# A change to a kernel

A Trainium2 kernel in raw Bass. Each change is traced through the code before it is run; then its result is given, and at the end why.

## The inputs

From the reference program:

~~~python
D_MODEL = 1024
BATCH = 1
SEQ = 2048
DEPTH = 1
HEAD_DIM = 64
ROPE_THETA = 10000.0
RMS_EPS = 1e-6
NEG_INF = -1e30
DIL_PAIRS = ((128, 1), (512, 4), (2048, 16))
DIL_HEADS = 4
DIL_TOTAL_HEADS = len(DIL_PAIRS) * DIL_HEADS
DIL_W = DIL_TOTAL_HEADS * HEAD_DIM
DIL_BLOCK = 64
SWA_Q_HEADS = 8
SWA_KV_HEADS = 2
SWA_WINDOW = 128
SWA_BLOCK = 128
SWA_QW = SWA_Q_HEADS * HEAD_DIM
SWA_KVW = SWA_KV_HEADS * HEAD_DIM
N_BRANCHES = 2
IN_SPLITS = tuple(int(v) for v in np.cumsum([DIL_W, DIL_W, DIL_W, SWA_QW, SWA_KVW, SWA_KVW, D_MODEL]))
IN_WIDTH = 3 * DIL_W + SWA_QW + 2 * SWA_KVW + N_BRANCHES * D_MODEL
MOE_GROUPS = 4
EXPERTS_PER_GROUP = 8
N_EXPERTS = MOE_GROUPS * EXPERTS_PER_GROUP
TOP_K = 2
D_EXPERT = 512
MOE_BLOCK = 128
N_MOD = 6
kernel_name = 'hybrid_dilated_swa_hmoe_adaln_encoder'
_drawn_inputs = setup_inputs
def setup_inputs(seed: int = 0) -> dict:
    key = jax.random.key(seed)
    ks = jax.random.split(key, 20)
    f32 = jnp.float32
    nrm = lambda k, shape, fan: jax.random.normal(k, shape, f32) * (fan ** -0.5)
    L, D = DEPTH, D_MODEL
    return {
        'x': jax.random.normal(ks[0], (BATCH, SEQ, D), f32),
        'c': jax.random.normal(ks[1], (BATCH, D), f32),
        'positions': jnp.broadcast_to(jnp.arange(SEQ, dtype=jnp.int32), (BATCH, SEQ)),
        'w_ada': nrm(ks[2], (L, D, N_MOD * D), D),
        'b_ada': 0.02 * jax.random.normal(ks[3], (L, N_MOD * D), f32),
        'g_mix': 1.0 + 0.05 * jax.random.normal(ks[4], (L, D), f32),
        'w_in': nrm(ks[5], (L, D, IN_WIDTH), D),
        'sink_logits': jax.random.normal(ks[6], (L, SWA_Q_HEADS), f32),
        'w_branch_a': nrm(ks[7], (L, DIL_HEADS * HEAD_DIM, D), DIL_HEADS * HEAD_DIM),
        'w_branch_b': nrm(ks[8], (L, SWA_QW, D), SWA_QW),
        'w_out': nrm(ks[9], (L, D, D), D),
        'g_ffn': 1.0 + 0.05 * jax.random.normal(ks[10], (L, D), f32),
        'w_group': nrm(ks[11], (L, D, MOE_GROUPS), D),
        'b_group': 0.01 * jax.random.normal(ks[12], (L, MOE_GROUPS), f32),
        'w_route': nrm(ks[13], (L, D, N_EXPERTS), D),
        'b_route': 0.01 * jax.random.normal(ks[14], (L, N_EXPERTS), f32),
        'w_expert_gate': nrm(ks[15], (L, N_EXPERTS, D, D_EXPERT), D),
        'w_expert_up': nrm(ks[16], (L, N_EXPERTS, D, D_EXPERT), D),
        'w_expert_down': nrm(ks[17], (L, N_EXPERTS, D_EXPERT, D), D_EXPERT),
        'g_final': 1.0 + 0.05 * jax.random.normal(ks[18], (D,), f32),
    }
def setup_inputs(seed=0):
    import zlib
    import numpy as np
    out = dict(_drawn_inputs(seed))
    spreads = {}
    factors = {'sink_logits': 8.0, 'b_group': 3.189, 'b_route': 3.824}
    for name, (base, spread) in spreads.items():
        noise = np.random.default_rng([zlib.crc32(name.encode()), seed]).standard_normal(out[name].shape)
        drawn = base * np.exp(spread * noise) if base else spread * noise
        out[name] = __import__('jax').numpy.asarray(drawn.astype(out[name].dtype))
    for name, factor in factors.items():
        out[name] = (out[name] * factor).astype(out[name].dtype)
    return out
~~~

## The kernel

This version passes the check below. Parts that the changes do not touch are left out, as marked.

~~~python
import numpy as np
import concourse.bass as bass
from concourse import mybir
from contextlib import ExitStack
F32 = mybir.dt.float32
F32R = mybir.dt.float32r
BF16 = mybir.dt.bfloat16
F16 = mybir.dt.float16
I32 = mybir.dt.int32
ALU = mybir.AluOpType
ACT = mybir.ActivationFunctionType
AX = mybir.AxisListType
ds = bass.ds
P = 128
SEQ = 2048
D = 1024
KD = D // P
TT = SEQ // P
HD = 64
# ... lines 20 to 23 left out
SCALE = HD ** -0.5
EPS = 1e-6
# ... lines 26 to 28 left out
E = 32
GROUPS = 4
PER_GROUP = E // GROUPS
DE = 512
KE = DE // P
BLK = 128
MAX_BLOCKS = SEQ * 2 // BLK + E
CHUNK = 512
PAD_ROWS = P
# ... lines 38 to 44 stand in the diff
EARLY, LATER = range(KD // 2), range(KD // 2, KD)
MOD_CHUNKS = N_MOD * D // CHUNK
MOD_HALVES = 2 * FIRST_MOD
WADA = 3
MOD_LOADS = (3, 3, 2, 0)
XBUF = 3
# ... lines 51 to 53 left out
OUT_LOADS = KD // 4
PASSES = 8
PASS_COLS = 384
TILES_PER_GROUP = 2 * TT
PIECE = PASS_COLS // 2
SWA_T0 = 3 * TILES_PER_GROUP
STEPS = 4 * TILES_PER_GROUP
# ... lines 61 to 63 left out
CHUNKS = SEQ // CHUNK
TILES = CHUNK // P
NJOBS = 6
def wait(eng, sem, n):
    if not (isinstance(n, int) and n <= 0):
        eng.wait_ge(sem, n)
class Chain:
    def __init__(self, eng, sem):
        self.eng, self.sem, self.n = eng, sem, 0
    def __call__(self, ins):
        ins.then_inc(self.sem, 1)
        self.n = self.n + 1
        return ins
    def join(self):
        wait(self.eng, self.sem, self.n)
def two_pi_parts():
    rest, parts = 2 * np.pi, []
    for bits in (8, 10, 24):
        scale = 2.0 ** (bits - 1 - np.floor(np.log2(rest)))
        parts.append(float(np.float32(np.floor(rest * scale) / scale)))
# ... lines 84 to 88 left out
def body(nc, A, out, ctx):
# ... lines 90 to 93 left out
    rows_d = dram("mod_rows", [N_MOD, D])
    mT_d = dram("mT_d", [P, KD, SEQ])
    x1_d = dram("x1_d", [SEQ, D])
    h2_d = dram("h2_d", [SEQ + PAD_ROWS // 2, D])
    y_d = dram("y_d", [2 * SEQ + PAD_ROWS, D])
    class Plan:
        def __init__(self, at):
            self.at = at
        def __call__(self, name, shape, dt=F32):
            size = int(np.prod(shape[1:])) * {F32: 4, F32R: 4, I32: 4, BF16: 2, F16: 2}[dt]
            t = nc.alloc_sbuf_tensor_at("sb_" + name, shape, dt, offset=self.at)
            self.at += (size + 31) // 32 * 32
            return t
# ... lines 107 to 196 left out
    tables = Plan(after_hT - KD * SEQ * 4)
    pair_w = tables("pair_w", [P, TT, 2])
# ... lines 199 to 210 left out
    m_in = [m5(f"m_in{c}", [P, KD, P]) for c in range(2)]
    m_hi = [m5(f"m_hi{c}", [P, KD, P], F32R) for c in range(2)]
    m_lo = [m5(f"m_lo{c}", [P, KD, P], F32R) for c in range(2)]
    x_in = [m5(f"x_in{c}", [P, D]) for c in range(2)]
    x1 = [m5(f"x1{c}", [P, D]) for c in range(2)]
    h2 = [m5(f"h2{c}", [P, D]) for c in range(2)]
    h2T = m5("h2T", [P, KD, P])
    sq2 = m5("sq2", [P, D])
    zero_rows = m5("zero_rows", [PAD_ROWS // 2, D])
    w_rt = m5("w_rt", [P, KD, GROUPS + E])
    st2 = m5("st2", [P, 8])
    assert m5.at <= nc.sbuf_usable_end
    m6 = Plan(tables.at + TT * (GROUPS + E) * 4)
# ... lines 224 to 265 left out
    m8 = Plan(tables.at)
    xg = m8("xg", [P, D])
    x_hiT = m8("x_hiT", [P, KD, P], F32R)
    x_loT = m8("x_loT", [P, KD, P], F32R)
    hg = m8("hg", [P, DE])
    h_hiT = m8("h_hiT", [P, KE, P], F32R)
    h_loT = m8("h_loT", [P, KE, P], F32R)
    y_sb = m8("y_sb", [P, D])
    gi = m8("gi", [P, 1], I32)
# ... lines 275 to 298 stand in the diff
    O_ps = ctx.enter_context(nc.psum_tensor("O_ps", [P, 512], F32))
    PS = [bank[0], bank[1], bank[2], S_ps[:, 0, :], S_ps[:, 1, :], E_ps[:, 0, :], E_ps[:, 1, :], O_ps]
    sems = {}
    def sem(name):
        if name not in sems:
            sems[name] = ctx.enter_context(nc.semaphore(name))
        return sems[name]
# ... lines 306 to 325 left out
    def units(g):
        return (0,) if g < 3 else (0, 1)
    def weight_row(n):
        return ((n // TT) % 2) * KD + (n % TT) // 2
    def gu_row(e, part, k):
        return ((e + 1) % 2 * 2 + part) * KD + k
# ... lines 332 to 337 stand in the diff
    def turn_bank(n):
        return PS[(0, 1, 3, 4, 5, 6, 7)[n % TURN_BANKS]][:]
    def late_piece(T):
        return T if isinstance(T, int) and 0 <= T < LATE else None
    def late_due(T, after):
        if isinstance(T, int) and T - after >= KD - 1 and (T - after) % KD == KD - 1 and (T - after) // KD < LATE_CHUNKS:
            return (T - after) // KD
        return None
    def schedule(eng, step):
# ... lines 347 to 349 left out
        def looped(g, first, last, loads):
            with eng.Fori(first // 2, last // 2) as i:
                for c in range(2):
                    step(2 * i + c, c, [g] * 5, loads)
        for g in range(4):
            T0 = g * TILES_PER_GROUP
            end = T0 + TILES_PER_GROUP - 2
# ... lines 357 to 360 left out
            elif g < 3:
                looped(g, T0 + 4, end, True)
            else:
                looped(g, T0 + 4, STEPS - TT - 2, True)
                straight(STEPS - TT - 2)
                straight(STEPS - TT - 1)
                looped(g, STEPS - TT, end, False)
            for T in range(end, T0 + TILES_PER_GROUP):
# ... lines 369 to 376 stand in the diff
    MERGE_STEP = {1: 0, 2: 1, 4: 2, 5: 3}
    JOB_STEP = 2
    def job_of(q, tile, rows):
        m = max(m for m, job in enumerate(JOBS) if any(t == tile and r == rows for t, r, _ in job))
        return NJOBS * q + m + 1
    def job_bank(q, m):
        return (2, 3, 6, 7, 2, 3)[m] if q == 0 else 4 * (m % 2) + 2
    @block.sync
    def _(sp):
# ... lines 386 to 388 left out
        def ada_half(n):
            j, h = n // 2, n % 2
            wait(sp, sem("mod_added"), (KD // 2) * (n - WADA + 1))
            sp.dma_start(wada[n % WADA][:], wv[:, h * (KD // 2):(h + 1) * (KD // 2), j * CHUNK:(j + 1) * CHUNK]).then_inc(sem(f"slot_in{n % WADA}"), 16)
        def x_in_round(q):
            wait(sp, sem("xT_done"), KD * (q - XBUF + 1))
            sp.dma_start(x_round[q % XBUF][:], xv[:, ROUND * q:ROUND * (q + 1), :]).then_inc(sem(f"x_in{q % 2}"), 16)
        def late_in(m):
            wait(sp, sem("late_added"), m - 1)
            j, k = FIRST_MOD + m // KD, m % KD
            sp.dma_start(late_w[m % 2][:].rearrange("p (a n) -> p a n", a=1), wv[:, k:k + 1, j * CHUNK:(j + 1) * CHUNK]).then_inc(sem(f"late_in{m % 2}"), 16)
        def late_offsets_in(i):
            wait(sp, sem("late_rows"), i)
            j = FIRST_MOD + i
            sp.dma_start(late_bias[:], A["b_ada"][0:1, j * CHUNK:(j + 1) * CHUNK]).then_inc(sem("g_in"), 16)
            if j // 2 == 4:
                sp.dma_start(late_gain[:], A["g_ffn"][0:1, (j % 2) * CHUNK:(j % 2 + 1) * CHUNK]).then_inc(sem("g_in"), 16)
# ... lines 406 to 409 left out
        def piece(n, c):
            if not isinstance(n, int) or n >= TT + 2:
                sp.wait_ge(sem("w_lo_ready"), n - 1)
            t = n % TT
            sp.dma_start(w_raw[c][:].rearrange("p (a b m) -> p a b m", a=1, b=1), wq[:, ds(n // TT, 1), ds(t // 2, 1), c * PIECE:(c + 1) * PIECE]).then_inc(sem(f"w_in{c}"), 16)
        sp.dma_start(c_col[:], A["c"].rearrange("a (k p) -> p (a k)", p=P), allow_slow_non_contiguous=True).then_inc(sem("c_in"), 16)
        sp.dma_start(bias_col[:], A["b_ada"][0:1, 0:2 * D].rearrange("a (j p) -> p (a j)", p=P), allow_slow_non_contiguous=True).then_inc(sem("g_in"), 16)
        sp.dma_start(gain_col[:], A["g_mix"][0:1, :].rearrange("a (j p) -> p (a j)", p=P), allow_slow_non_contiguous=True).then_inc(sem("g_in"), 16)
# ... lines 418 to 429 left out
        for h in range(2):
            rows = slice(h * (KD // 2), (h + 1) * (KD // 2))
            sp.dma_start(w_first[:, rows, :].rearrange("p (a k) m -> p a k m", a=1), wq[:, 0:1, rows, :]).then_inc(sem(f"w_in{h}"), 16)
# ... lines 433 to 437 left out
        def step(T, c, gs, loads):
# ... lines 439 to 445 left out
            if g is not None:
                S = T - 3
                s, t = (S // TT) % 2, tile_of(S)
                tok = first_token(g, t)
                for u in units(g):
# ... lines 451 to 459 left out
                    sp.dma_start(dst, src).then_inc(sem(f"o_out{1 - c}{u}"), 16)
# ... lines 461 to 463 left out
        for c in range(2):
            sp.wait_ge(sem(f"o_out{c}0"), 16 * STEPS // 2)
            sp.wait_ge(sem(f"o_out{c}1"), 16 * TILES_PER_GROUP // 2)
        gv = A["w_gb"]
        def gate_piece(tile, j, last_use):
            wait(sp, sem("g_lo_ready"), last_use)
            cols = slice(j * (GATE_COLS // 2), (j + 1) * (GATE_COLS // 2))
            sp.dma_start(g_raw[j][:], gv[ds(tile, 1), :, cols].rearrange("a p m -> (a p) m")).then_inc(sem(f"g_in{j}"), 16)
        odv = o_dil.rearrange("g (t p) m -> p t g m", p=P)
        obv = o_swa.rearrange("(t p) m -> p t m", p=P)
        def merge_in(j):
# ... lines 475 to 477 left out
            sp.dma_start(od[j % 2][:], odv[:, j]).then_inc(sem(f"od_in{j % 2}"), 16)
            sp.dma_start(ob[j % 2][:], obv[:, j]).then_inc(sem(f"od_in{j % 2}"), 16)
# ... lines 480 to 496 left out
        sp.wait_ge(sem("merged"), CHUNKS * KD)
        sp.wait_ge(sem("g_lo_ready"), 2 * CHUNKS * KD)
        def tile_in(t, c):
            sp.dma_start(m_in[c][:], mT_d[:, :, ds(t * P, P)]).then_inc(sem(f"m_in{c}"), 16)
            sp.dma_start(x_in[c][:], xv[:, ds(t, 1), :].rearrange("p a n -> p (a n)")).then_inc(sem(f"x_in{c}"), 16)
        for k in range(KD):
            wait(sp, sem("wo_lo_ready"), k - 3)
            sp.dma_start(wo_raw[k % 4][:], wov[:, k, :]).then_inc(sem(f"slot_in{k % 4}"), 16)
            if k == 0:
                for c in range(2):
                    sp.wait_ge(sem(f"mT_out{c}"), 16 * (CHUNKS * KD // 2 + 1))
                tile_in(0, 0)
            if k == 3:
                sp.wait_ge(sem("rows_out"), 16 * LATE_CHUNKS)
                for n, (t, row) in enumerate(((gt1b, 2), (A2b, 4), (B2b, 3))):
                    sp.dma_start(t[:], rows_d[row:row + 1, :].broadcast_to([P, D])).then_inc(sem("rows_in"), 16)
                sp.dma_start(w_rt[:], A["w_rt"].rearrange("(k p) n -> p k n", p=P)).then_inc(sem("rows_in"), 16)
                sp.wait_ge(sem("zero_rows"), 1)
                sp.dma_start(h2_d[SEQ:SEQ + PAD_ROWS // 2, :], zero_rows[:]).then_inc(sem("pads_out"), 16)
        def tile_out(t, c):
            sp.wait_ge(sem("h2_ready"), t + 1)
            sp.dma_start(x1_d[ds(t * P, P), :], x1[c][:]).then_inc(sem(f"x1_out{c}"), 16)
            sp.dma_start(h2_d[ds(t * P, P), :], h2[c][:]).then_inc(sem(f"x1_out{c}"), 16)
        tile_in(1, 1)
        with sp.Fori(0, TT // 2 - 1) as i:
# ... lines 522 to 532 left out
        sp.sem_inc(sem("h2_stored"), 1)
        sp.wait_ge(sem("logits_ready"), TT)
        sp.dma_start(r_bias[:], A["b_rt"][0:1, :].broadcast_to([P, GROUPS + E])).then_inc(sem("rows_in"), 16)
        wgu_v = A["w_gate_up"].rearrange("e (k p) n -> p e k n", p=P)
        wd_v = A["w_expert_down"].rearrange("a e (k p) n -> p (a e) k n", p=P)
        def gu_piece(e, k, slot):
            sp.dma_start(w_in[slot][:].rearrange("p (a n) -> p a n", a=1), wgu_v[:, ds(e, 1), k, :]).then_inc(sem(f"ring_in{slot}"), 16)
        def dn_piece(e, k, slot):
            sp.dma_start(w_in[slot][:].rearrange("p (a n) -> p a n", a=1), wd_v[:, ds(e, 1), k, :]).then_inc(sem(f"ring_in{slot}"), 16)
        for k in range(KD):
            slot = (k + 2 * RING - KD) % RING
            if k >= RING:
                sp.wait_ge(sem("gu_lo_ready"), k - RING + 1)
            gu_piece(0, k, slot)
        def expert_in(e):
            for j in range(PIECES):
                if j >= RING:
                    sp.wait_ge(sem("gu_lo_ready"), KD * (e + 1) + j - RING + 1)
                elif isinstance(e, int) and e == 0:
                    sp.wait_ge(sem("gu_lo_ready"), KD - RING + j + 1)
                elif j < RING - KE:
                    sp.wait_ge(sem("gu_lo_ready"), KD * e + RING + j + 1)
                else:
                    sp.wait_ge(sem("dn_lo_ready"), KE * e - RING + j + 1)
                if j < KD:
                    gu_piece(e + 1, j, j % RING)
                else:
                    dn_piece(e, j - KD, j % RING)
        expert_in(0)
        with sp.Fori(1, E - 1) as e:
            expert_in(e)
# ... lines 564 to 606 stand in the diff
        ch(nc.gpsimd.memset(ident[:], 0.0))
        ch(nc.gpsimd.memset(ones_col, 1.0))
        ch(nc.gpsimd.memset(eps_col, EPS))
        ch(nc.gpsimd.memset(half_pi, float(np.pi / 2)))
        ch.join()
        nc.gpsimd.affine_select(out=ident[:], in_=ident[:], compare_op=ALU.not_equal, fill=1.0, base=0,
# ... lines 613 to 646 left out
        def scale_rows(q):
            pool.wait_ge(sem("rstd"), q + 1)
            for r in POOL_ROWS[q]:
                row = x_round[q % XBUF][:, r, :]
                nc.gpsimd.tensor_scalar(row, row, rstd1[:, ROUND * q + r:ROUND * q + r + 1], None, ALU.mult).then_inc(sem("xn_pool"), 1)
# ... lines 652 to 655 left out
        for q in range(1, ROUNDS):
            scale_rows(q)
        pool.wait_ge(sem("sumsq"), TT)
# ... lines 659 to 674 left out
        def step(T, c, gs, loads):
            if gs[0] is not None:
                lower_tile(T + 1, 1 - c, gs[0])
            if loads and not (isinstance(T, int) and T + TT >= PASSES * TT):
# ... lines 679 to 685 left out
        with pool.Fori(0, CHUNKS * KD // 2) as i:
            for c in range(2):
                lower_gate(2 * i + c, c)
        def lower_tile_out(t, c):
            pool.wait_ge(sem("m_hi_ready"), t + 1)
            nc.gpsimd.tensor_tensor(m_lo[c][:], m_in[c][:], m_hi[c][:].bitcast(F32), ALU.subtract).then_inc(sem("m_lo_ready"), 1)
# ... lines 692 to 695 left out
        with pool.Fori(1, TT // 2) as i:
# ... lines 697 to 714 left out
        def gather_block(g):
            nc.gpsimd.tensor_copy(gi[:], gather_idx[:, ds(g, 1)]).then_inc(sem("gi_ready"), 1)
            pool.wait_ge(sem("gi_ready"), g + 1)
            pool.sem_inc(sem("row_dmas"), 1)
            nc.gpsimd.indirect_dma_start(xg[:], None, h2_d, bass.IndirectOffsetOnAxis(ap=gi[:, 0:1], axis=0)).then_inc(sem("xg_in"), 16)
        def scatter_block(g):
# ... lines 721 to 723 left out
            pool.sem_inc(sem("row_dmas"), 1)
            nc.gpsimd.indirect_dma_start(y_d, bass.IndirectOffsetOnAxis(ap=si[:, 0:1], axis=0), y_sb[:], None).then_inc(sem("y_out"), 16)
        pool.sem_inc(sem("y_free"), 1)
# ... lines 727 to 731 left out
        with pool.Fori(1, total) as g:
            pool.wait_ge(sem("xgT_done"), g + 2)
            gather_block(g + 2)
            scatter_block(g - 1)
            pool.wait_ge(sem("y_out"), 16 * g)
            pool.sem_inc(sem("y_free"), 1)
        scatter_block(total - 1)
# ... lines 739 to 744 stand in the diff
        nc.scalar.activation(c_sil[:], c_col[:], ACT.Silu).then_inc(sem("c_silu"), 1)
        def raise_tile(T, c, g):
            tok = first_token(g, tile_of(T))
            nc.scalar.activation(h_hi[c][:], hT[:, :, ds(tok, P, step=dilation(g))], ACT.Copy).then_inc(sem("h_hi_ready"), 1)
        def raise_piece(T, c):
            act.wait_ge(sem(f"w_in{c}"), 16 * (T // 2 + 2))
# ... lines 751 to 753 left out
            nc.scalar.activation(w_hi[:, ds(k, 1), c * PIECE:(c + 1) * PIECE], raw, ACT.Copy).then_inc(sem("w_hi_ready"), 1)
        def squares(q):
            act.wait_ge(sem(f"x_in{q % 2}"), 16 * (q // 2 + 1))
            for r in range(ROUND):
                t = ROUND * q + r
                wait(act, sem("sumsq"), t)
                nc.scalar.activation(sq1[:], x_round[q % XBUF][:, r, :], ACT.Square, accum_out=ssq1[:, t:t + 1]).then_inc(sem("sumsq"), 1)
            act.wait_ge(sem("sumsq"), ROUND * (q + 1))
            at = slice(ROUND * q, ROUND * (q + 1))
            nc.scalar.activation(rms1[:, at], ssq1[:, at], ACT.Sqrt, bias=eps_col, scale=1.0 / D).then_inc(sem("rms"), 1)
        def scale_rows(q):
            act.wait_ge(sem("rstd"), q + 1)
            for r in range(ROUND):
                if r not in POOL_ROWS[q]:
                    row = x_round[q % XBUF][:, r, :]
                    nc.scalar.activation(row, row, ACT.Copy, scale=rstd1[:, ROUND * q + r:ROUND * q + r + 1]).then_inc(sem("xn_act"), 1)
        def take_blocks(q):
            act.wait_ge(sem("columns"), 1)
            for k in range(1, KD, 2):
                act.wait_ge(sem("xT_done"), KD * q + k + 1)
                nc.scalar.activation(hT[:, k, q * CHUNK:(q + 1) * CHUNK], turn_bank(KD * q + k), ACT.Identity, bias=B1[:, k:k + 1], scale=A1[:, k:k + 1]).then_inc(sem("h_all_act"), 1)
        def raise_first(i):
            act.wait_ge(sem(f"w_in{i // 2}"), 16)
            rows = slice(2 * i, 2 * i + 2)
            nc.scalar.activation(w_hi[:, rows, :], w_first[:, rows, :], ACT.Copy).then_inc(sem("w_hi_ready"), 4)
# ... lines 779 to 787 left out
        nc.scalar.activation(cos_t[:], turn[:], ACT.Sin, bias=half_pi, scale=-1.0).then_inc(sem("angles_ready"), 1)
# ... lines 789 to 802 left out
        def take_projection(T, c, g):
            act.wait_ge(sem("proj_done"), T + 1)
            wait(act, sem("rot_done"), T)
# ... lines 806 to 815 left out
        def step(T, c, gs, loads):
# ... lines 817 to 821 left out
            def probs_T(u):
# ... lines 823 to 828 left out
                nc.scalar.activation(eT[:, :, 0:w], src, ACT.Copy).then_inc(sem("eT_ready"), 1)
            def exponentials(u):
# ... lines 831 to 833 left out
                row = o_row[c][u]
                for h in range(2):
                    last = nc.scalar.activation(e_sb[u][:, h, 0:w], e_sb[u][:, h, 0:w], ACT.Exp, bias=row[:, h, HD:HD + 1],
                                                scale=SCALE, accum_out=row[:, h, HD + 1:HD + 2])
# ... lines 838 to 894 left out
        for q in range(CHUNKS):
            more = q + 1 < CHUNKS
            for n in range(KD):
# ... lines 898 to 913 left out
                act.dma_start(mT_d[:, n:n + 1, q * CHUNK:(q + 1) * CHUNK], mg[c][:].rearrange("p (a s) -> p a s", a=1)).then_inc(sem(f"mT_out{c}"), 16)
        def high_out(k):
            act.wait_ge(sem(f"slot_in{k % 4}"), 16 * (MOD_LOADS[k % 4] + k // 4 + 1))
            nc.scalar.activation(wo_hi[:, k, :], wo_raw[k % 4][:], ACT.Copy).then_inc(sem("wo_hi_ready"), 1)
        high_out(0)
        def high_tile(t, c, i):
            act.wait_ge(sem(f"m_in{c}"), 16 * (i + 1))
            wait(act, sem("y_done"), t - 1)
            nc.scalar.activation(m_hi[c][:], m_in[c][:], ACT.Copy).then_inc(sem("m_hi_ready"), 1)
        def norm_tile(t, c):
            act.wait_ge(sem("x1_ready"), t + 1)
            nc.scalar.activation(sq2[:], x1[c][:], ACT.Square, accum_out=st2[:, 0:1]).then_inc(sem("sumsq"), 1)
            act.wait_ge(sem("meansq"), t + 1)
            nc.scalar.activation(st2[:, 2:3], st2[:, 1:2], ACT.Sqrt).then_inc(sem("rms"), 1)
# ... lines 928 to 947 left out
        with act.Fori(1, TT // 2 - 1) as i:
# ... lines 949 to 954 left out
        def gate_up_high(e, k, slot, count):
            act.wait_ge(sem(f"ring_in{slot}"), count)
            nc.scalar.activation(gu[:, ds(gu_row(e, 0, k), 1), :], w_in[slot][:].rearrange("p (a n) -> p a n", a=1), ACT.Copy).then_inc(sem("gu_hi_ready"), 1)
        def next_expert_high(g, e, pieces):
            wait(act, sem("gu_done"), g)
            for j in pieces:
                gate_up_high(e + 1, j, j % RING, ring_count(e, j))
        def down_high(g, e, extra=0):
            wait(act, sem("down_done"), g)
            for k in range(KE):
                slot = (KD + k) % RING
                act.wait_ge(sem(f"ring_in{slot}"), ring_count(e, KD + k) - extra)
                nc.scalar.activation(dn_hi[:, k, :], w_in[slot][:], ACT.Copy).then_inc(sem("dn_hi_ready"), 1)
        def rows_T(g):
            act.wait_ge(sem("xgT_done"), g + 1)
            if not isinstance(g, int) or g > 0:
                act.wait_ge(sem("gu_done"), g)
            for j in range(2):
                last = nc.scalar.activation(x_hiT[:, 4 * j:4 * j + 4, :], PS[2 + j][:].rearrange("p (k s) -> p k s", k=4), ACT.Copy)
            last.then_inc(sem("xT_high"), 1)
        def rows_out(g):
            act.wait_ge(sem("down_done"), g + 1)
            act.wait_ge(sem("y_free"), g + 1)
            for j in range(2):
                last = nc.scalar.activation(y_sb[:, j * 512:(j + 1) * 512], PS[4 + j][:], ACT.Copy)
            last.then_inc(sem("y_ready"), 1)
        def block_head(g):
            act.wait_ge(sem("gu_done"), g + 1)
            wait(act, sem("hT_done"), g)
            nc.scalar.activation(hg[:], PS[0][:], ACT.Silu).then_inc(sem("silu_done"), 1)
            rows_T(g + 1)
        def block_tail(g):
            if not isinstance(g, int):
                rows_out(g - 1)
            act.wait_ge(sem("hT_done"), g + 1)
            nc.scalar.activation(h_hiT[:], PS[6][:].rearrange("p (k s) -> p k s", k=KE), ACT.Copy).then_inc(sem("hT_high"), 1)
        for k in range(KD):
            slot = (k + 2 * RING - KD) % RING
            gate_up_high(0, k, slot, 16 * (k // RING + 1))
        act.sem_inc(sem("y_ready"), 1)
# ... lines 995 to 1001 left out
        with act.Fori(1, total) as g:
            e = act.value_load(expert_of[0:1, ds(g, 1)], min_val=0, max_val=E - 1)
            e_was = act.value_load(expert_of[0:1, ds(g - 1, 1)], min_val=0, max_val=E - 1)
            with act.If(e_was < e):
                with act.If(e < E - 1):
                    next_expert_high(g, e, EARLY)
                    block_head(g)
                    next_expert_high(g, e, LATER)
# ... lines 1010 to 1015 stand in the diff
            with act.Else():
# ... lines 1017 to 1051 stand in the diff
        link = lambda ins: (ch(ins), ch.join())
        def add_chunk(j):
            for k in range(KD):
                n, m = 2 * j + k // (KD // 2), KD * j + k
                if k % (KD // 2) == 0:
                    dve.wait_ge(sem(f"slot_in{n % WADA}"), 16 * (n // WADA + 1))
                wait(dve, sem("mod_added"), m)
                acc, w, by = mod_sum[j % 2][:], wada[n % WADA][:, k % (KD // 2), :], c_sil[:, k:k + 1]
                if k == 0:
                    wait(dve, sem("mod_mm"), j - 1)
                    ins = nc.vector.tensor_scalar(acc, w, by, None, ALU.mult)
                else:
                    ins = nc.vector.scalar_tensor_tensor(acc, w, by, acc, ALU.mult, ALU.add)
                ins.then_inc(sem("mod_added"), 1)
        def take_columns():
            dve.wait_ge(sem("mod_mm"), FIRST_MOD)
            dve.wait_ge(sem("g_in"), 32)
# ... lines 1069 to 1071 left out
            dve.sem_inc(sem("columns"), 1)
        def row_stats(q):
            dve.wait_ge(sem("rms"), q + 1)
            at = slice(ROUND * q, ROUND * (q + 1))
            nc.vector.reciprocal(rstd1[:, at], rms1[:, at]).then_inc(sem("rstd"), 1)
# ... lines 1077 to 1090 left out
        dve.sem_inc(sem("turned"), 1)
# ... lines 1092 to 1107 left out
        def rotary(S, g):
            row = tile_of(S) + (0 if g == 3 else TT * g)
            nh = 4 if g < 3 else 5
            dve.wait_ge(sem("proj_evicted"), S + 1)
            wait(dve, sem("qkT_done"), S)
            cos_b = cos_t[:, ds(row, 1), :].broadcast_to([P, 2 * nh, HALF])
            sin_b = sin_t[:, ds(row, 1), :].broadcast_to([P, nh, HALF])
# ... lines 1115 to 1122 left out
        def late_add(m):
            i, k = m // KD, m % KD
            dve.wait_ge(sem(f"late_in{m % 2}"), 16 * (m // 2 + 1))
            wait(dve, sem("late_added"), m)
            acc, w, by = late_sum[i % 2][:], late_w[m % 2][:], c_sil[:, k:k + 1]
            if k == 0:
                wait(dve, sem("late_mm"), i - 1)
                ins = nc.vector.tensor_scalar(acc, w, by, None, ALU.mult)
            else:
                ins = nc.vector.scalar_tensor_tensor(acc, w, by, acc, ALU.mult, ALU.add)
            ins.then_inc(sem("late_added"), 1)
        def late_take(i):
            j = FIRST_MOD + i
            dve.wait_ge(sem("late_mm"), i + 1)
            dve.wait_ge(sem("g_in"), 32 + 16 * (i + 1) + 16 * min(max(j - 7, 0), 2))
            wait(dve, sem("rows_out"), 16 * i)
            ins = nc.vector.tensor_tensor(late_row[:], PS[4][0:1, :], late_bias[:], ALU.add)
            if j // 2 == 4:
                link(ins)
                ins = nc.vector.scalar_tensor_tensor(late_row[:], late_row[:], 1.0, late_gain[:], ALU.add, ALU.mult)
            ins.then_inc(sem("late_rows"), 1)
        def step(T, c, gs, loads):
            g1, g2, g3 = gs[2], gs[3], gs[4]
            if g1 is not None:
                S = T - 1
# ... lines 1148 to 1166 left out
            for u in (0, 1):
                if g2 is not None and u in units(g2):
                    S = T - 2
# ... lines 1170 to 1195 left out
                if g3 is not None and u in units(g3):
                    S = T - 3
                    n = unit(g3, S, u)
                    row = o_row[1 - c][u]
# ... lines 1200 to 1214 left out
        def lower_chunk(q, k, cc):
            dve.wait_ge(sem("x_hi_ready"), KD * q + k + 1)
            at = (slice(None), ds(k, 1), ds(q * CHUNK, CHUNK))
# ... lines 1218 to 1243 left out
        def lower_rows(q):
            for b in range(3):
                dve.wait_ge(sem("o_hi_ready"), 3 * q + b + 1)
                at = (slice(None), slice(2 * b, 2 * b + 2), slice(None))
# ... lines 1248 to 1254 left out
        for q in range(CHUNKS):
            more = q + 1 < CHUNKS
# ... lines 1257 to 1273 left out
        dve.wait_ge(sem("rows_in"), 64)
# ... lines 1275 to 1283 left out
            dve.wait_ge(sem("sumsq"), 1 * TT + t + 1)
            nc.vector.tensor_scalar(st2[:, 1:2], st2[:, 0:1], 1.0 / D, EPS, ALU.mult, ALU.add).then_inc(sem("meansq"), 1)
            dve.wait_ge(sem("rms"), ROUNDS + t + 1)
            nc.vector.reciprocal(st2[:, 3:4], st2[:, 2:3]).then_inc(sem("rstd"), 1)
            dve.wait_ge(sem("rstd"), ROUNDS + t + 1)
# ... lines 1289 to 1302 left out
        dve.wait_ge(sem("rows_in"), 80)
# ... lines 1304 to 1363 left out
        def wide_rows(row, n):
            return row[:].rearrange("p (a n) -> p a n", a=1).broadcast_to([P, TT, n])
# ... lines 1366 to 1378 left out
        dve.sem_inc(sem("tables_ready"), 1)
        def gate_up_low(e, k, slot, count):
            dve.wait_ge(sem("gu_hi_ready"), count)
            raw = w_in[slot][:].rearrange("p (a n) -> p a n", a=1)
            nc.vector.tensor_tensor(gu[:, ds(gu_row(e, 1, k), 1), :], raw, gu[:, ds(gu_row(e, 0, k), 1), :].bitcast(F32), ALU.subtract).then_inc(sem("gu_lo_ready"), 1)
        def next_expert_low(e, pieces):
            for j in pieces:
                gate_up_low(e + 1, j, j % RING, KD * (e + 1) + j + 1)
        def down_low(e):
            for k in range(KE):
                dve.wait_ge(sem("dn_hi_ready"), KE * e + k + 1)
                nc.vector.tensor_tensor(dn_lo[:, k, :], w_in[(KD + k) % RING][:], dn_hi[:, k, :].bitcast(F32), ALU.subtract).then_inc(sem("dn_lo_ready"), 1)
# ... lines 1391 to 1402 left out
        for k in range(KD):
            gate_up_low(0, k, (k + 2 * RING - KD) % RING, k + 1)
# ... lines 1405 to 1411 left out
        with dve.Fori(1, total) as g:
# ... lines 1413 to 1418 left out
                    next_expert_low(e, LATER)
                with dve.Else():
                    block_head(g)
                block_tail(g)
                down_low(e)
            with dve.Else():
# ... lines 1425 to 1474 stand in the diff
        pe.wait_ge(sem("c_silu"), 1)
        def mod_columns(j):
            pe.wait_ge(sem("mod_added"), KD * (j + 1))
            for c in range(CHUNK // P):
                last = nc.tensor.matmul(bank[2][:, 4 * j + c:4 * j + c + 1], mod_sum[j % 2][:, c * P:(c + 1) * P], ones_col, start=True, stop=True)
            last.then_inc(sem("mod_mm"), 1)
# ... lines 1481 to 1495 left out
        for q in range(1, ROUNDS):
# ... lines 1497 to 1499 left out
        def project(T, c, g, ks):
            row = ((T // TT) % 2) * KD
            for k in ks:
                for a, (x, w) in enumerate(((h_hi, w_hi), (h_hi, w_lo), (h_lo, w_hi))):
                    last = nc.tensor.matmul(bank[c][:, 0:PASS_COLS].rearrange("p (a m) -> p a m", a=1), x[c][:, k, :], w[:, ds(row + k, 1), :], start=(k == 0 and a == 0), stop=(k == KD - 1 and a == 2))
            if ks[-1] == KD - 1:
                last.then_inc(sem("proj_done"), 1)
        def step(T, c, gs, loads):
            g, g1, g2, g3 = gs[1], gs[2], gs[3], gs[4]
            if g is not None:
                pe.wait_ge(sem("h_lo_ready"), T + 1)
                pe.wait_ge(sem("w_lo_ready"), TT * (T // TT) + TT)
                wait(pe, sem("proj_evicted"), T - 1)
                project(T, c, g, (0, 1, 2, 3))
            if late_due(T, 2) is not None:
                i = late_due(T, 2)
                pe.wait_ge(sem("late_added"), KD * (i + 1))
                wait(pe, sem("late_rows"), i)
# ... lines 1518 to 1531 left out
            two = (g2 == 3 or g3 == 3)
            for u in (0, 1):
# ... lines 1534 to 1541 left out
                if g2 is not None and u in units(g2):
                    S = T - 2
# ... lines 1544 to 1548 left out
                    wait(pe, sem("masked"), n)
# ... lines 1550 to 1561 left out
                if g3 is not None and u in units(g3):
                    S = T - 3
                    n = unit(g3, S, u)
                    pe.wait_ge(sem("eT_ready"), n + 1)
                    wait(pe, sem("o_done"), n)
# ... lines 1567 to 1575 left out
        pe.sem_inc(sem("gates_done"), 2)
# ... lines 1577 to 1658 left out
        pe.wait_ge(sem("rows_in"), 64)
# ... lines 1660 to 1702 left out
            last.then_inc(sem("gu_done"), 1)
# ... lines 1704 to 1770 left out
~~~

## The check

Each version is built for the chip and then run in the instruction-level simulator with its race detector on. The run must end, and the outputs must be finite and agree with the reference within bounds. A version can fail by a data race, a semaphore race, a deadlock, NaN or inf, wrong values, a read of memory that it has not written, or a refusal by the build. The simulator fills memory that was never written with NaN and refuses most reads of bytes that still belong to an earlier tile.

## Change 1, to the kernel above

~~~diff
--- before.py
+++ after.py
@@ -38,7 +38,8 @@
 ROUND = 4
 ROUNDS = SEQ // P // ROUND
 FIRST_MOD = 4
-LAG = ROUND + 1
+PAIRS = TT // 2
+W_LOADS = 1 + 7 * 16 // 2
 RING = 6
 PIECES = KD + KE
 assert PIECES == 2 * RING
@@ -275,24 +276,29 @@
     si = m8("si", [P, 1], I32)
     dn_hi = m8("dn_hi", [P, KE, D], F32R)
     dn_lo = m8("dn_lo", [P, KE, D], F32R)
+    gu_at = m8.at
     gu = m8("gu", [P, 4 * KD, 2 * DE], F32R)
     assert m8.at - 2 * KD * 2 * DE * 4 >= m6.at
     ring_at = m8.at
     w_in = [m8(f"w_in{s}", [P, 2 * DE]) for s in range(RING)]
     assert m8.at <= nc.sbuf_usable_end, (m8.at, nc.sbuf_usable_end)
-    m9 = Plan(tables.at)
-    yp = [m9(f"yp{r}", [P, 2, D]) for r in range(ROUND)]
-    acc = m9("acc", [P, 2 * ROUND, D])
-    sq3 = m9("sq3", [P, D])
-    ssq3 = m9("ssq3", [P, ROUND])
-    ms3 = m9("ms3", [P, ROUND])
-    rms3 = m9("rms3", [P, ROUND])
-    rstd3 = m9("rstd3", [P, ROUND])
-    assert m9.at <= ring_at
+    assert E % 2 == 0 and 2 * KD == TT and 2 * DE == D
+    xl = Plan(gu_at + TT * D * 4)("xl", [P, TT, D])
     early = Plan(ring_at)
     gt2b = early("gt2b", [P, D])
     gfb = early("gfb", [P, D])
-    xl = [early(f"xl{r}", [P, D]) for r in range(ROUND)]
+    m9 = Plan(tables.at)
+    front = (6, 8, 2)
+    yp = [m9(f"yp{t}", [P, 2, D]) for t in range(front[0])]
+    sq3 = m9("sq3", [P, D])
+    ssq3 = m9("ssq3", [P, TT])
+    ms3 = m9("ms3", [P, TT])
+    rms3 = m9("rms3", [P, TT])
+    rstd3 = m9("rstd3", [P, TT])
+    assert m9.at <= gu_at
+    for place, n in ((Plan(gu_at), front[1]), (early, front[2])):
+        yp += [place(f"yp{len(yp) + i}", [P, 2, D]) for i in range(n)]
+    assert len(yp) == TT and early.at <= nc.sbuf_usable_end
     bank = [ctx.enter_context(nc.psum_tensor(f"bank{i}", [P, 512], F32)) for i in range(3)]
     S_ps = ctx.enter_context(nc.psum_tensor("S_ps", [P, 2, 512], F32))
     E_ps = ctx.enter_context(nc.psum_tensor("E_ps", [P, 2, 512], F32))
@@ -332,6 +338,15 @@
     def ring_count(e, j):
         first = 2 if j % RING >= 2 * RING - KD else 1
         return 16 * (first + 2 * e + j // RING + 1)
+    ring_loads = lambda slot: ring_count(E - 2, slot + RING) // 16 + (slot >= 2)
+    Y_IN = [(f"ring_in{s}", 16 * (ring_loads(s) + 1)) for s in range(RING)]
+    Y_IN += [(f"x_in{c}", 16 * (ROUNDS // 2 + TT // 2 + 1)) for c in range(2)]
+    Y_IN += [(f"od_in{c}", 16 * (TT + 1)) for c in range(2)]
+    Y_IN += [(f"mT_out{c}", 16 * (CHUNKS * KD // 2 + 2)) for c in range(2)]
+    Y_IN += [(f"w_in{c}", 16 * (W_LOADS + 1)) for c in range(2)]
+    Y_IN += [(f"o_out{c}1", 16 * (TILES_PER_GROUP // 2 + 1)) for c in range(2)]
+    X1_IN = [(f"m_in{c}", 16 * (TT // 2 + 1)) for c in range(2)] + [(f"g_in{c}", 16 * (CHUNKS * KD + 1)) for c in range(2)]
+    assert len(Y_IN) == TT
     def group_of(T):
         return min(max(T, 0) // TILES_PER_GROUP, 3)
     TURN_BANKS = 7
@@ -369,8 +384,6 @@
                 straight(T)
         for T in range(STEPS, STEPS + 3):
             straight(T)
-    def acc_row(t):
-        return acc[:, ds(t % (2 * ROUND), 1), :].rearrange("p a n -> p (a n)")
     JOBS = ([(0, "b", k) for k in range(4)], [(u, "a", k) for k in range(2) for u in range(2)], [(1, "b", k) for k in range(4)],
             [(2, "b", k) for k in range(4)], [(u, "a", k) for k in range(2) for u in (2, 3)], [(3, "b", k) for k in range(4)])
     assert len(JOBS) == NJOBS
@@ -564,43 +577,22 @@
         for k in range(KE):
             sp.wait_ge(sem("dn_lo_ready"), KE * (E - 2) + k + 1)
             dn_piece(E - 1, k, (KD + k) % RING)
+        sp.wait_ge(sem("half_free"), 1)
+        x1v = x1_d.rearrange("(t p) n -> p t n", p=P)
+        for r in range(4):
+            sp.dma_start(xl[:, 4 * r:4 * r + 4, :], x1v[:, 4 * r:4 * r + 4]).then_inc(sem(X1_IN[r][0]), 16)
         sp.wait_ge(sem("dn_lo_ready"), KE * E)
         for t, row in ((gt2b, rows_d[5:6, :]), (gfb, A["g_final"].rearrange("(a n) -> a n", a=1))):
             sp.dma_start(t[:], row.broadcast_to([P, D])).then_inc(sem("rows_in"), 16)
         yv = y_d[0:2 * SEQ, :].rearrange("(t p two) n -> p t two n", p=P, two=2)
-        x1v = x1_d.rearrange("(t p) n -> p t n", p=P)
         ov = out.rearrange("a (t p) n -> p (a t) n", p=P)
-        def x1_in(t, r):
-            sp.dma_start(xl[r][:], x1v[:, ds(t, 1)].rearrange("p a n -> p (a n)")).then_inc(sem(f"slot_in{r}"), 16)
-        def outputs_in(t, r):
-            sp.dma_start(yp[r][:], yv[:, ds(t, 1)].rearrange("p a two n -> p (a two) n")).then_inc(sem(f"slot_in{r}"), 16)
-        def last_out(t, r):
+        sp.wait_ge(sem("experts_done"), 1)
+        for t in range(TT):
+            sp.dma_start(yp[t][:], yv[:, t]).then_inc(sem(Y_IN[t][0]), 16)
+        for t in range(TT):
             sp.wait_ge(sem("out_ready"), t + 1)
-            sp.dma_start(ov[:, ds(t, 1), :].rearrange("p a n -> p (a n)"), acc_row(t)).then_inc(sem(f"out_stored{r}"), 16)
-        for r in range(ROUND):
-            sp.sem_inc(sem(f"out_stored{r}"), 16)
-            x1_in(r, r)
-        sp.wait_ge(sem("experts_done"), 1)
-        for r in range(ROUND):
-            outputs_in(r, r)
-        def last_round(q, more):
-            for r in range(ROUND):
-                t = ROUND * q + r
-                if more:
-                    sp.wait_ge(sem("acc_ready"), t + 1)
-                    outputs_in(t + ROUND, r)
-                    x1_in(t + ROUND, r)
-                if not isinstance(t, int) or t >= LAG:
-                    last_out(t - LAG, (r - LAG) % ROUND)
-        last_round(0, True)
-        last_round(1, True)
-        with sp.Fori(2, TT // ROUND - 1) as q:
-            last_round(q, True)
-        last_round(TT // ROUND - 1, False)
-        for t in range(TT - LAG, TT):
-            last_out(t, t % ROUND)
-        for r in range(ROUND):
-            sp.wait_ge(sem(f"out_stored{r}"), 16 * (TT // ROUND + 1))
+            sp.dma_start(ov[:, t, :], yp[t][:, 0, :]).then_inc(sem("out_stored"), 16)
+        sp.wait_ge(sem("out_stored"), 16 * TT)
     @block.gpsimd
     def _(pool):
         ch = Chain(pool, sem("pool_chain"))
@@ -739,6 +731,10 @@
         pool.wait_ge(sem("y_out"), 16 * total)
         pool.wait_ge(sem("xg_in"), 16 * (total + 2))
         pool.sem_inc(sem("experts_done"), 1)
+        pool.wait_ge(sem("rows_in"), 112)
+        for t in range(TT):
+            pool.wait_ge(sem("mixed"), t + 1)
+            nc.gpsimd.tensor_tensor(yp[t][:, 0, :], yp[t][:, 0, :], gt2b[:], ALU.mult).then_inc(sem("gated_rows"), 1)
     @block.scalar
     def _(act):
         act.wait_ge(sem("c_in"), 16)
@@ -1010,6 +1006,8 @@
                     block_tail(g)
                     down_high(g, e)
                 with act.Else():
+                    act.wait_ge(sem("gu_done"), g)
+                    act.sem_inc(sem("half_free"), 1)
                     block_head(g)
                     block_tail(g)
                     down_high(g, e, 16)
@@ -1017,35 +1015,23 @@
                 block_head(g)
                 block_tail(g)
         rows_out(total - 1)
-        def weigh(q, r):
-            t = ROUND * q + r
-            act.wait_ge(sem(f"slot_in{r}"), 16 * (MOD_LOADS[r] + OUT_LOADS) + 32 * (q + 1))
-            wait(act, sem(f"out_stored{r}"), 16 * q)
-            act.sem_inc(sem("last_waits"), 1)
-            w0 = pair_w[:, ds(t, 1), 0:1].rearrange("p a b -> p (a b)")
-            nc.scalar.activation(acc_row(t), yp[r][:, 0, :], ACT.Copy, scale=w0).then_inc(sem("first_weighed"), 1)
-        def roots(q):
-            act.wait_ge(sem("meansq"), TT + q + 1)
-            nc.scalar.activation(rms3[:], ms3[:], ACT.Sqrt).then_inc(sem("rms"), 1)
-        def last_round(q, more):
-            for r in range(ROUND):
-                if r < ROUND - 1:
-                    weigh(q, r + 1)
-                elif more:
-                    weigh(q + 1, 0)
-                if r == 0 and not (isinstance(q, int) and q == 0):
-                    roots(q - 1)
-                t = ROUND * q + r
-                wait(act, sem("sumsq"), 2 * TT + t)
-                act.wait_ge(sem("acc_ready"), t + 1)
-                act.sem_inc(sem("last_waits"), 1)
-                nc.scalar.activation(sq3[:], acc_row(t), ACT.Square, accum_out=ssq3[:, r:r + 1]).then_inc(sem("sumsq"), 1)
-        weigh(0, 0)
-        last_round(0, True)
-        with act.Fori(1, TT // ROUND - 1) as q:
-            last_round(q, True)
-        last_round(TT // ROUND - 1, False)
-        roots(TT // ROUND - 1)
+        def weigh(t):
+            act.wait_ge(sem(Y_IN[t][0]), Y_IN[t][1])
+            nc.scalar.activation(yp[t][:, 0, :], yp[t][:, 0, :], ACT.Copy, scale=pair_w[:, t, 0:1]).then_inc(sem("first_weighed"), 1)
+        def squares_of(t):
+            act.wait_ge(sem("acc_ready"), t + 1)
+            wait(act, sem("sumsq"), 2 * TT + t)
+            nc.scalar.activation(sq3[:], yp[t][:, 0, :], ACT.Square, accum_out=ssq3[:, t:t + 1]).then_inc(sem("sumsq"), 1)
+        def roots(r):
+            act.wait_ge(sem("meansq"), ROUNDS + TT + r + 1)
+            nc.scalar.activation(rms3[:, 2 * r:2 * r + 2], ms3[:, 2 * r:2 * r + 2], ACT.Sqrt).then_inc(sem("rms"), 1)
+        for t in range(TT + 4):
+            if t < TT:
+                weigh(t)
+            if 0 <= t - 3 < TT:
+                squares_of(t - 3)
+            if t >= 4 and t % 2 == 1:
+                roots((t - 5) // 2)
     @block.vector
     def _(dve):
         ch = Chain(dve, sem("dve_chain"))
@@ -1425,50 +1411,34 @@
                 block_head(g)
                 block_tail(g)
         dve.wait_ge(sem("rows_in"), 112)
-        def total_row(q, r):
-            t = ROUND * q + r
-            steps_done = [0]
-            def link3(ins):
-                steps_done[0] += 1
-                ins.then_inc(sem("last_step"), 1)
-                dve.wait_ge(sem("last_step"), 2 * t + steps_done[0])
-            w1 = pair_w[:, ds(t, 1), 1:2].rearrange("p a b -> p (a b)")
-            row = acc_row(t)
+        def mix(t):
             dve.wait_ge(sem("first_weighed"), t + 1)
-            link3(nc.vector.scalar_tensor_tensor(row, yp[r][:, 1, :], w1, row, ALU.mult, ALU.add))
-            link3(nc.vector.tensor_tensor(row, row, gt2b[:], ALU.mult))
-            nc.vector.tensor_tensor(row, row, xl[r][:], ALU.add).then_inc(sem("acc_ready"), 1)
-        def means(q):
-            dve.wait_ge(sem("sumsq"), 2 * TT + ROUND * (q + 1))
-            nc.vector.tensor_scalar(ms3[:], ssq3[:], 1.0 / D, EPS, ALU.mult, ALU.add).then_inc(sem("meansq"), 1)
-        def inverse_roots(q):
-            dve.wait_ge(sem("rms"), ROUNDS + TT + q + 1)
-            nc.vector.reciprocal(rstd3[:], rms3[:]).then_inc(sem("rstd"), 1)
-            dve.wait_ge(sem("rstd"), ROUNDS + TT + q + 1)
-        def finish(t, r):
-            nc.vector.scalar_tensor_tensor(acc_row(t), acc_row(t), rstd3[:, r:r + 1], gfb[:], ALU.mult, ALU.mult).then_inc(sem("out_ready"), 1)
-        def last_round(q):
-            for r in range(ROUND):
-                t = ROUND * q + r
-                total_row(q, r)
-                if not isinstance(q, int) or t >= ROUND:
-                    if r == 0:
-                        if not isinstance(q, int) or q > 1:
-                            finish(t - LAG, ROUND - 1)
-                        means(q - 1)
-                    else:
-                        if r == 1:
-                            inverse_roots(q - 1)
-                        finish(t - LAG, r - 1)
-        last_round(0)
-        last_round(1)
-        with dve.Fori(2, TT // ROUND) as q:
-            last_round(q)
-        finish(TT - LAG, ROUND - 1)
-        means(TT // ROUND - 1)
-        inverse_roots(TT // ROUND - 1)
-        for r in range(ROUND):
-            finish(TT - ROUND + r, r)
+            nc.vector.scalar_tensor_tensor(yp[t][:, 0, :], yp[t][:, 1, :], pair_w[:, t, 1:2], yp[t][:, 0, :], ALU.mult, ALU.add).then_inc(sem("mixed"), 1)
+        def add_residual(t):
+            dve.wait_ge(sem(X1_IN[t // 4][0]), X1_IN[t // 4][1])
+            dve.wait_ge(sem("gated_rows"), t + 1)
+            nc.vector.tensor_tensor(yp[t][:, 0, :], yp[t][:, 0, :], xl[:, t, :], ALU.add).then_inc(sem("acc_ready"), 1)
+        def means(r):
+            dve.wait_ge(sem("sumsq"), 2 * TT + 2 * r + 2)
+            nc.vector.tensor_scalar(ms3[:, 2 * r:2 * r + 2], ssq3[:, 2 * r:2 * r + 2], 1.0 / D, EPS, ALU.mult, ALU.add).then_inc(sem("meansq"), 1)
+        def finish(r):
+            dve.wait_ge(sem("rms"), ROUNDS + TT + r + 1)
+            nc.vector.reciprocal(rstd3[:, 2 * r:2 * r + 2], rms3[:, 2 * r:2 * r + 2]).then_inc(sem("rstd"), 1)
+            dve.wait_ge(sem("rstd"), ROUNDS + TT + r + 1)
+            for t in (2 * r, 2 * r + 1):
+                nc.vector.scalar_tensor_tensor(yp[t][:, 0, :], yp[t][:, 0, :], rstd3[:, t:t + 1], gfb[:], ALU.mult, ALU.mult).then_inc(sem("out_ready"), 1)
+        for t in range(TT + 2):
+            if t < TT:
+                mix(t)
+            if t >= 2:
+                add_residual(t - 2)
+            if t >= 5 and t % 2 == 1:
+                means((t - 5) // 2)
+            if t >= 6 and t % 2 == 0:
+                finish((t - 6) // 2)
+        means(PAIRS - 1)
+        finish(PAIRS - 2)
+        finish(PAIRS - 1)
     @block.tensor
     def _(pe):
         pe.wait_ge(sem("ident_ready"), 1)
~~~

### Trace

1. The diff, hunk by hunk.
 - Constants: `LAG` goes; `PAIRS` = 8 and `W_LOADS` = 57 come.
 - Memory: `xl` becomes one [P, 16, 1024] tile inside `gu`. There are sixteen `yp` tiles in three places, and `acc` goes. `ssq3`, `ms3`, `rms3` and `rstd3` widen to [P, 16].
 - `Y_IN` and `X1_IN`: older DMA semaphores reused, with absolute counts.
 - `acc_row` goes.
 - sync: x1 loads early behind `half_free`; all `yp` loads after `experts_done`; stores from `yp[t][:, 0, :]`.
 - gpsimd: a multiply by `gt2b`, counted by `gated_rows`.
 - scalar: `half_free` raised in the last-expert branch; new `weigh`, `squares_of`, `roots`.
 - vector: new `mix`, `add_residual`, `means`, `finish`.

2. Space, in bytes. From `tables.at`, m8 holds 3·4096 + 3·2048 + 4096 + 2·32 + 2·16384 = 55360 before `gu_at`. m9 holds 6·8192 + 4096 + 4·64 = 53504, so `assert m9.at <= gu_at` holds. `gu` has 32 rows of 4096. `yp6` to `yp13` take 65536, which is rows 0 to 15, and `xl` takes rows 16 to 31. `early` holds 8192 + 16384 = 24576, exactly the six ring slots. In the `yp +=` comprehension `len(yp)` is still 6, then 14, so the names are distinct. The space fits.

3. Does `xl` overwrite live weights? `gu_row(e, part, k)` is `((e + 1) % 2 * 2 + part) * KD + k`. Expert 31 gets rows 0 to 15 and expert 30 gets rows 16 to 31. In the branch for the first block g of expert 31, ACT runs `act.wait_ge(sem("gu_done"), g)` and then `sem_inc(sem("half_free"), 1)`. Blocks 0 to g-1 have then finished their gate and up products, and no expert 32 is loaded. Closed by the `gu_done` wait.

4. Do the `yp` loads hit anything live? They follow `experts_done`, which Pool raises after `y_out` reaches 16·total and `xg_in` reaches 16·(total+2). The last scatter depends on the last `rows_out`, hence on the last down products, so dn, h and `gu` rows 0 to 15 are spent. `gt2b` and `gfb` in slots 0 and 1 keep their wait `dn_lo_ready` ≥ KE·E. `yp14` and `yp15` lie in slots 2 to 5, whose final down pieces have been lowered by then.

5. Reused DMA counts.
 - ring: the first loads give slots 4 and 5 two and the others one. Thirty-one experts add 62 to each slot, and the last down pieces use slots 2 to 5. `ring_count(30, slot + 6) // 16` is first + 62, plus one for slot ≥ 2: matches.
 - `x_in`: 2 rounds + 8 tiles. `od_in`: 8·2 = 16. `m_in`: 8. `o_out{c}1`: SP's own wait fixes 16.
 - `mT_out`: SP waits for 16·(16 + 1) earlier, so the next load makes 18, as written.
 - `w_in`: `raise_piece` waits 16·(T // 2 + 2), reaching 57 at T = 111, so 58 is next.
 - `g_in{j}`: 64 `g_lo_ready` over two halves gives 32. The calling lines are left out, but this agrees.

6. Operands and shapes. `yv[:, t]` is [P, 2, D] against `yp[t]`; `x1v[:, 4r:4r+4]` is [P, 4, D]; `ov[:, t, :]` is [P, D]. Pool's multiply has only SBUF fp32 operands, which is legal. `rows_in` totals 64 + 16 + 32 = 112, so `gt2b` has landed. The chain for one tile is `first_weighed`, `mixed`, `gated_rows`, `acc_ready`, `sumsq`, each at t+1 past its base, so the in-place writes to half 0 are ordered.

7. Bases of the shared compute counters. `sumsq`: TT from the first phase and TT from `norm_tile`, giving 2·TT as written. `rms`: `squares` adds ROUNDS and `norm_tile` adds TT, giving ROUNDS + TT, as `finish` uses. `rstd` has the same base. What of `meansq`? The new line is `act.wait_ge(sem("meansq"), ROUNDS + TT + r + 1)`, where the removed one was `TT + q + 1`.

8. Who raises `meansq`? The second norm: `nc.vector.tensor_scalar(st2[:, 1:2], ...).then_inc(sem("meansq"), 1)`, once per tile, which is 16. The first phase takes its root straight from `ssq1` with `scale=1.0 / D` and `bias=eps_col`, with no mean step. `norm_tile` waits for `meansq` ≥ t + 1 from t = 0, so its base there is zero. The removed `roots` also started from TT in the passing code. Could left-out lines add four? Before or during the second norm they would make `norm_tile`'s wait pass before its own mean was written, contrary to that wait's purpose; later ones would have let the removed `roots` pass early in the same way. The base is therefore 16, and `roots(0)` demands 21 where `means(0)` yields 17.

9. Does it merely wait longer, or never end? ACT by hand: t = 0 to 2 weigh; t = 3 `weigh(3)`, `squares_of(0)`; t = 4 `weigh(4)`, `squares_of(1)`; t = 5 `weigh(5)`, `squares_of(2)`, `roots(0)`. ACT halts there with `first_weighed` = 6 and `sumsq` = 32 + 3 = 35. DVE: `add_residual(t - 2)` runs up to tile 3 at t = 5, then `means(0)` needs 34 and raises `meansq` to 17. At t = 6 `mix(6)` needs `first_weighed` ≥ 7, which only ACT can raise. `means(1)` would need `sumsq` ≥ 36 in any case, also ACT's. Pool waits for `mixed` ≥ 7. SP waits for `out_ready` ≥ 1, which comes from `finish(0)`, later on DVE. Nothing can carry `meansq` from 17 to 21. The cycle is ACT on DVE and DVE on ACT.

10. Would a correct base have let the interleaving run? DVE at t = 6 does `mix(6)`, `add_residual(4)`, then `finish(0)`, while ACT after `roots(0)` goes on to `weigh(6)`. So the order itself has no cycle, and the threshold alone causes the stop.

11. Weighing. Space, overlays and the in-place chain close on printed lines, and the DMA counts agree. The `meansq` threshold exceeds its reachable value on every schedule, and before any output row is stored. The forecast is a hang in the final phase: ACT at `roots(0)` and DVE at `mix(6)`.

Verdict before the run: it deadlocks (chance of passing: 3 in 100).

### Result

The version deadlocked.

~~~text
DeadlockException: Deadlock detected!
simulate(): machine quiescent with 18 timeline(s) still parked — deadlock:
  core 0 I-1484: parked on SemWait { wait: SyncWait { sync_type: semaphore, id: 158, ant_name: Some("out_ready"), wait_mode: sem_ge_imm, wait_value: Some(1), wait_reg: None }, receive_overhead_ns: 0 }
  core 0 I-17776: parked on SemWait { wait: SyncWait { sync_type: semaphore, id: 97, ant_name: Some("barrier_Pool_Activation_PE_DVE_SP_release"), wait_mode: sem_ge_imm, wait_value: Some(1), wait_reg: None }, receive_overhead_ns: 12 }
  core 0 I-2356: parked on SemWait { wait: SyncWait { sync_type: semaphore, id: 186, ant_name: Some("mixed"), wait_mode: sem_ge_imm, wait_value: Some(7), wait_reg: None }, receive_overhead_ns: 35 }
  core 0 I-4834: parked on SemWait { wait: SyncWait { sync_type: semaphore, id: 209, ant_name: Some("meansq"), wait_mode: sem_ge_imm, wait_value: Some(21), wait_reg: None }, receive_overhead_ns: 8 }
[cut]
~~~

## Trying a fix

Steps 7 to 9 found this fault: the message's `meansq` ≥ 21 is ACT at `roots(0)`, `mixed` ≥ 7 is Pool, and `out_ready` ≥ 1 is SP. DVE's wait is not among the printed lines before the cut. The base must be TT.

~~~diff
--- before.py
+++ after.py
@@ -1024,5 +1024,5 @@
             nc.scalar.activation(sq3[:], yp[t][:, 0, :], ACT.Square, accum_out=ssq3[:, t:t + 1]).then_inc(sem("sumsq"), 1)
         def roots(r):
-            act.wait_ge(sem("meansq"), ROUNDS + TT + r + 1)
+            act.wait_ge(sem("meansq"), TT + r + 1)
             nc.scalar.activation(rms3[:, 2 * r:2 * r + 2], ms3[:, 2 * r:2 * r + 2], ACT.Sqrt).then_inc(sem("rms"), 1)
         for t in range(TT + 4):
~~~

`roots(0)` now asks for 17, which `means(0)` supplies, and `roots(7)` asks for 24, the final count. `rms` and `rstd` keep their ROUNDS + TT base, because the first phase raises both. The patch adds no memory and no increment. What remains is a fault the hang hid: a race in the closing pairs or on a reused DMA semaphore. The printed counts and the interleaving agree, so that risk looks small. Chance of passing: 88 in 100.

The patched version passed the check.

The pass confirms that `meansq` enters the final phase at 16 and that nothing else in the change trips the check; the patched version was not run on a chip. The patch cures the fault: ACT still waits for the mean that each `roots(r)` reads, and no overlap or part of the change is given up. The printed code shows no other place with this slip.

## Why change 1 failed

The rule comes from the code: a threshold that alone orders a read must cover the increments that precede it on that semaphore plus those it means to wait for, and it must never exceed what can arrive while its engine is parked there. `ROUNDS` belongs in the base of `rms`, which `squares` raises, and not in that of `meansq`. Before the change, `roots` counted from `TT` alone. The Trainium skill's page on debugging hangs names unsatisfiable semaphore waits as a cause of hangs, so a chip would hang too; not run there.

The trace in hindsight. Steps 8 and 9 decided it, and both hold: the base of `meansq`, and the cycle between `roots(0)` and `mix(6)`. Step 5 leaned on left-out calling lines for `g_in{j}`, and step 8 inferred that no hidden line raises `meansq`; the deadlock and the pass with `TT + r + 1` settle the latter. The pass of the patched version also bears out, in the simulator, the overlays, DMA counts and interleaving of steps 2 to 6 and 10, since the repair changes nothing else.

To carry over. When a change rewrites waits on semaphores that count on from earlier phases, recount each semaphore's earlier increments separately: `rms` and `rstd` carry `ROUNDS + TT` here, while `meansq` carries only `TT`.
